# A change to a kernel

A Trainium2 kernel in Tile for eight cores. Each change is traced through the code before it is run; then its result is given, and at the end why.

## The inputs

From the reference program:

~~~python
D_MODEL = 1024
BATCH = 1
SEQ = 1024
DEPTH = 1
CTX_LEN = 256
GRID_W = 64
HEAD_DIM = 64
BRANCH_WIDTH = 512
N_BRANCH = 3
A_HEADS = 8
A_KV_HEADS = 2
WINDOW = 128
B_HEADS = 8
B_KV_HEADS = 2
C_HEADS = 4
C_DK = 128
C_DV = 128
CHUNK = 64
BLOCK = 128
D_FF = 2816
CONV_W = 3
ROPE_THETA = 10000.0
AXIS_ROPE_DIM = HEAD_DIM // 2
N_MOD = 6
EPS = 1e-6
NEG_BIG = -1e30
PROJ_SIZES = (A_HEADS * HEAD_DIM, A_KV_HEADS * HEAD_DIM, A_KV_HEADS * HEAD_DIM,
              B_HEADS * HEAD_DIM, B_KV_HEADS * HEAD_DIM, B_KV_HEADS * HEAD_DIM,
              C_HEADS * C_DK, C_HEADS * C_DK, C_HEADS * C_DK, C_HEADS * C_DV, C_HEADS * C_DV,
              N_BRANCH * D_MODEL)
PROJ_WIDTH = sum(PROJ_SIZES)
kernel_name = 'hybrid_gated_swa_axial_hgrn2_dit'
_drawn_inputs = setup_float32
def setup_float32(seed: int = 0) -> dict:
    key = jax.random.key(0)
    ks = jax.random.split(key, 22)
    nrm = lambda k, shape, s: jax.random.normal(k, shape, jnp.float32) * s
    L = DEPTH
    return {
        'x': nrm(ks[0], (BATCH, SEQ, D_MODEL), 1.0),
        'c': nrm(ks[1], (BATCH, D_MODEL), 1.0),
        'ctx': nrm(ks[2], (BATCH, CTX_LEN, D_MODEL), 1.0),
        'c_ctx': nrm(ks[3], (D_MODEL,), 1.0),
        'w_mod': nrm(ks[4], (L, D_MODEL, N_MOD * D_MODEL), 0.5 * D_MODEL ** -0.5),
        'b_mod': nrm(ks[5], (L, N_MOD * D_MODEL), 0.02),
        'norm_mix': 1.0 + nrm(ks[6], (L, D_MODEL), 0.05),
        'norm_ffn': 1.0 + nrm(ks[7], (L, D_MODEL), 0.05),
        'w_in': nrm(ks[8], (L, D_MODEL, PROJ_WIDTH), D_MODEL ** -0.5),
        'sink_a': nrm(ks[9], (L, A_HEADS), 0.5),
        'qn_b': 1.0 + nrm(ks[10], (L, HEAD_DIM), 0.05),
        'kn_b': 1.0 + nrm(ks[11], (L, HEAD_DIM), 0.05),
        'lb_fwd': nrm(ks[12], (L, C_HEADS * C_DK), 1.0),
        'lb_bwd': nrm(ks[13], (L, C_HEADS * C_DK), 1.0),
        'gn_c': 1.0 + nrm(ks[14], (L, C_DV), 0.05),
        'w_branch': nrm(ks[15], (L, N_BRANCH, BRANCH_WIDTH, D_MODEL), BRANCH_WIDTH ** -0.5),
        'w_out': nrm(ks[16], (L, D_MODEL, D_MODEL), D_MODEL ** -0.5),
        'w_up': nrm(ks[17], (L, D_MODEL, 2 * D_FF), D_MODEL ** -0.5),
        'w_dw': nrm(ks[18], (L, CONV_W, 2 * D_FF), CONV_W ** -0.5),
        'b_dw': nrm(ks[19], (L, 2 * D_FF), 0.02),
        'w_down': nrm(ks[20], (L, D_FF, D_MODEL), D_FF ** -0.5),
        'norm_final': 1.0 + nrm(ks[21], (D_MODEL,), 0.05),
    }
def setup_float32(seed=0):
    import zlib
    import numpy as np
    out = dict(_drawn_inputs(seed))
    spreads = {}
    factors = {'ctx': 4.834,
     'b_mod': 2.888,
     'norm_mix': 6.753,
     'norm_ffn': 3.6,
     'sink_a': 8.0,
     'qn_b': 8.0,
     'kn_b': 8.0,
     'gn_c': 8.0,
     'b_dw': 22.115}
    for name, (base, spread) in spreads.items():
        noise = np.random.default_rng([zlib.crc32(name.encode()), seed]).standard_normal(out[name].shape)
        drawn = base * np.exp(spread * noise) if base else spread * noise
        out[name] = jnp.asarray(drawn.astype(out[name].dtype))
    for name, factor in factors.items():
        out[name] = (out[name] * factor).astype(out[name].dtype)
    return out
def setup_inputs():
    return {k: jnp.asarray(v).astype(jnp.bfloat16) for k, v in setup_float32(0).items()}
~~~

## The kernel

This version passes the check below. Parts that the changes do not touch are left out, as marked.

~~~python
import numpy as np
import ml_dtypes
from contextlib import ExitStack
from concourse import mybir
import concourse.bass as bass
from concourse.libnrt import PhysicalAddress, logical_to_physical_core_id, get_dma_mask_from_physical
BF = mybir.dt.bfloat16
F32 = mybir.dt.float32
I32 = mybir.dt.int32
U8 = mybir.dt.uint8
AF = mybir.ActivationFunctionType
OP = mybir.AluOpType
AX = mybir.AxisListType
G8 = [list(range(8))]
EPS = 1e-6
def input_shard_spec():
    ax = ("core_a", "core_b", "hbm")
    return {"x": (None, ax, None), "ctx": (None, ax, None)}
def _tables():
    p = np.arange(128)
    ident = (p[:, None] == p[None, :]).astype(np.float32)
    anti = (p[:, None] + p[None, :] == 127).astype(np.float32)
# ... lines 23 to 26 left out
    B = 1
# ... lines 28 to 47 left out
def kernel(tc, ins, outs):
    with ExitStack() as es:
        _body(tc, ins, outs, es)
def _body(tc, ins, outs, es):
    nc = tc.nc
    T, SP = nc.tensor, nc.sync
# ... lines 54 to 57 left out
        def __init__(self, eng):
            self.eng = eng
        def __getattr__(self, n):
            f = getattr(self.eng, n)
            if n not in names:
                return f
            def g(*a, **k):
                i = f(*a, **k)
                return tc.keep_in_program_order(i) if hold[0] else i
            return g
    V, A, P = InOrder(nc.vector), InOrder(nc.scalar), InOrder(nc.gpsimd)
    act, tt, ts, stt = A.activation, V.tensor_tensor, V.tensor_scalar, V.scalar_tensor_tensor
    strict = [True]
    def pin(i):
        return tc.keep_in_program_order(i) if strict[0] else i
    def ptt(*a):
        return tc.keep_in_program_order(P.tensor_tensor(*a))
    def mm(*a, **k):
        return pin(T.matmul(*a, **k))
    def tr(*a):
        return pin(T.transpose(*a))
    def run(g, n=None):
        while n is None or n > 0:
            if next(g, 0) == 0:
                return
            n = None if n is None else n - 1
# ... lines 84 to 91 left out
    ps = es.enter_context(tc.psum_pool(name="ps", bufs=4))
    pa = es.enter_context(tc.psum_pool(name="pa", bufs=2))
    def pst(shape, dt=F32):
        return ps.tile(shape, dt, name="mm")
    def psh(shape, dt=F32):
        return pa.tile(shape, dt, name="hg")
    slots = {"KT": "s0", "Sall": "s3", "qhp": "s3", "mg": "s3", "xo": "s3", "fB": "s18", "xm": "s19", "X0": "s18", "X1": "s0", "X3": "s5",
             "E": "s19", "dSl": "s19", "Rm": "s17", "mr": "s17", "pay": "s5", "tg": "s5", "mgb": "s6", "qf": "s6",
             "mT": "s7", "kh2": "s7", "mgb1": "s8", "xmb": "s8", "gch": "s40", "dgm": "s40", "kh0": "s8", "h2T": "s9", "sc": "s9", "kls": "s11", "ch": "s11", "ob0": "s11", "ob1": "s15",
             "osend": "s12", "payc": "s12", "xhT": "s13", "vct": "s30", "kcs": "s30", "Kp": "s31", "yc": "s31", "kc": "s32", "VAl": "s32", "kl": "s15", "Sb": "s14", "gc": "s13", "xh": "s18", "cx": "s3", "junk0": "s14", "junk": "s14", "gfin": "s22",
             "qT0": "s20", "qT1": "s21", "kh1": "s22", "kh3": "s23"}
    def sb(shape, dt, name):
        return cp.tile(shape, dt, name=name, tag="t" + slots.get(name, "_" + name))
    KT = sb([128, 10, 4, 192], BF, "KT")
    VV = sb([128, 10, 4, 65], BF, "VV")
# ... lines 107 to 126 left out
    def send(i, dst, src, pat):
        kind = "rearrange" if "S f" in pat.split("->")[0] or "S e" in pat.split("->")[0] else "repeat"
        return i, dst, cc.remote_dma_broadcast_einops(dst, src, remote_sem=cc.sems[i], **{kind: pat})
    def wait(t_):
        cc.wait_inc(cc.sems[t_[0]], t_[2], acquire=[t_[1]])
    A2A, AG = "R p S f -> S p R f", "R p f -> S p R f"
    xt = sb([128, 1024], BF, "xt")
    cx = sb([32, 1024], BF, "cx")
    rows = sb([64, 128], BF, "rows")
    cbf = sb([128, 384], BF, "cbf")
    ident, anti, ones = cbf[:, 0:128], cbf[:, 128:256], cbf[:, 256:384]
    def rowload(eng, i, nm, n):
        src = ins[nm][:] if nm == "c_ctx" else ins[nm][0]
        eng.dma_start(out=rows[i:i + n], in_=src.rearrange("(a b) -> a b", b=128))
# ... lines 141 to 144 left out
    A.dma_start(out=xt[:], in_=ins["x"][0])
    P.dma_start(out=cx[:], in_=ins["ctx"][0])
    rowload(P, 0, "norm_mix", 8)
    rowload(P, 8, "norm_ffn", 8)
# ... lines 149 to 154 left out
    def wload(parts, shape=(128, 8, 512), w=None):
        w = wp.tile(list(shape), BF, name="w") if w is None else w
        for o, i in parts:
            dst = o(w)
            h = max(1, dst.shape[1] // 2)
            for lo, hi in ((0, h), (h, dst.shape[1])) if dst.shape[1] > 1 and len(parts) == 1 else ((0, dst.shape[1]),):
                ins_ = SP.dma_start(out=dst[:, lo:hi], in_=i[:, lo:hi])
                loads.append(ins_)
                if gate:
                    tc.add_manual_dep(ins_.ins, gate[0].ins.name, mybir.DependencyInfo(mybir.DependencyClass.Sync, mybir.DependencyReason.DATA), reason="halo first")
                if len(loads) > 3:
                    tc.add_manual_dep(ins_.ins, loads[-4].ins.name, mybir.DependencyInfo(mybir.DependencyClass.Sync, mybir.DependencyReason.DATA), reason="pace")
# ... lines 167 to 178 left out
    def later(out, in_):
        small.append(lambda: SP.dma_start(out=out, in_=in_))
# ... lines 181 to 189 left out
    def win(c0):
        return wload([(lambda w: w[:], w_in[:, :, c0:c0 + 512])])
# ... lines 192 to 213 left out
    def rstd_of(*a):
        h, hold[0] = hold[0], False
        r = rstd_(*a)
        hold[0] = h
        return r
    def rstd_(ss, n, name, np_=None, w=None):
        np_, w = np_ or ss.shape[0], w or ss.shape[1]
        def t_(sfx, dt=F32):
            return tp.tile([128, w], dt, name="r%d%s" % (w, sfx))[0:np_]
# ... lines 223 to 242 left out
    def rstd_sq(ss, name):
        t = sb([128, 2], F32, name)
        V.reduce_sum(t[:, 0:1], ss[:], axis=AX.X)
        act(t[:, 1:2], t[:, 0:1], AF.Sqrt, scale=1.0 / 1024, bias=epst[:])
        V.reciprocal(t[:, 0:1], t[:, 1:2])
        return t[:, 0:1]
# ... lines 249 to 255 left out
    def gather(dst, src, pat, **kw):
        pairs = [(dst, src)] if not isinstance(dst, list) else list(zip(dst, src))
        with tc.collective(replica_groups=G8, shared_outs=[d for d, _ in pairs], sems=len(pairs)) as cc:
            ns = [cc.remote_dma_broadcast_einops(d, s, remote_sem=r, **{kw.get("kind", "repeat"): pat}) for (d, s), r in zip(pairs, cc.sems)]
            for (d, s), r, n in zip(pairs, cc.sems, ns):
                cc.wait_inc(r, n, acquire=[d])
    def pms(*a):
        tc.keep_in_program_order(P.memset(*a))
# ... lines 264 to 268 left out
    E = sb([128, 8, 128], F32, "E")
# ... lines 270 to 294 left out
    ssc = sb([32, 1], F32, "ssc")
    act(junk[0:32], cx[:], AF.Square, accum_out=ssc[:])
    rx = rstd_of(ssx, 1024, "rx")
    rc = rstd_of(ssc, 1024, "rc")
    xh = sb([128, 1024], BF, "xh")
    ts(xh[:], xt[:], rx, None, OP.mult)
    ch = sb([32, 1024], BF, "ch")
    ts(ch[:], cx[:], rc, None, OP.mult)
    xp = pst([128, 8, 128], BF)
    for k in range(8):
# ... lines 305 to 316 left out
    tt(mods[:], mod_g[:].rearrange("p r (i c) -> p (r i) c", c=2), vecT[:, 16:32].unsqueeze(2).broadcast_to([128, 16, 2]), OP.add)
    s1 = sb([128, 8, 2], F32, "s1")
    stt(s1[:], mods[:, 8:16], 1.0, vecT[:, 0:8].unsqueeze(2).broadcast_to([128, 8, 2]), OP.add, OP.mult)
    hT = sb([128, 8, 160], BF, "hT")
    for k in range(8):
        ts(hT[:, k, 0:128], xhT[:, k, 0:128], s1[:, k, 0:1], mods[:, k, 0:1], OP.mult, OP.add)
        if k % 2:
            act(hT[:, k, 128:160], xhT[:, k, 128:160], AF.Identity, bias=mods[:, k, 1:2], scale=s1[:, k, 1:2])
        else:
            ts(hT[:, k, 128:160], xhT[:, k, 128:160], s1[:, k, 1:2], mods[:, k, 1:2], OP.mult, OP.add)
    zqs, qbs = {}, {}
    def qproj(br, w):
        z = pa.tile([128, 512], F32, name="acc")
        for k in range(8):
            mm(z[:], lhsT=hT[:, k, 0:128], rhs=w[:, k, :], start=k == 0, stop=k == 7)
        zqs[br] = z
    def qfin(br):
        rt = P.tensor_tensor if br == 0 else tt
        z = zqs[br]
        qn = tp.tile([128, 512], F32, name="qn", bufs=1)
# ... lines 337 to 343 left out
        qb = tp.tile([128, 8, 64], BF, name="qb", bufs=3)
# ... lines 345 to 347 left out
        a_ = tp.tile([128, 8, 64], F32, name="dg", bufs=1)
        b_ = tp.tile([128, 8, 64], F32, name="rpa", bufs=1)
        sw = src.rearrange("p h (a b) -> p h a b", b=2)[:, :, :, ::-1]
        rt(a_[:], src, tab[:, 0].unsqueeze(1).broadcast_to([128, 8, 64]), OP.mult)
        yield 1
        rt(b_[:].rearrange("p h (a b) -> p h a b", b=2), sw, tab[:, 1].rearrange("p (a b) -> p a b", b=2).unsqueeze(1).broadcast_to([128, 8, 32, 2]), OP.mult)
        yield 1
        rt(qb[:], a_[:], b_[:], OP.add)
        yield 1
    def qtrans(br, qb):
        qp = pst([64, 8, 128], BF)
        for h in range(8):
            tr(qp[:, h], qb[:, h], ident)
        act(qTs[br][0:64], qp[:], AF.Copy)
    def ssum64(src, n, np_):
        sq = tp.tile([128, 512], F32, name="sq", bufs=1)
        act(sq[0:np_, 0:n * 64], src, AF.Square)
        ss = tp.tile([128, 8], F32, name="ss8")
        V.reduce_sum(ss[0:np_, 0:n], sq[0:np_, 0:n * 64].rearrange("p (a b) -> p a b", b=64), axis=AX.X)
        return ss
    def fproj(dr, w):
        for h in range(4):
# ... lines 370 to 372 left out
            th = tp.tile([128, 160], F32, name="thf")
# ... lines 374 to 380 left out
    kvp = pa.tile([128, 512], F32, name="acc")
    for k in range(8):
        mm(kvp[:], lhsT=hT[:, k, 0:128], rhs=wkv[:, k, :], start=k == 0, stop=k == 7)
    kvc = pa.tile([128, 512], F32, name="acc")
# ... lines 385 to 396 left out
    for t_, i in ((tq, 0), (tk, 1)):
        sw = qkn[:, i].rearrange("p (a b) -> p a b", b=2)[:, :, ::-1]
        tc.keep_in_program_order(P.tensor_tensor(t_[:, 1, 0], t_[:, 0, 0], qkn[:, i], OP.mult))
        tc.keep_in_program_order(P.tensor_tensor(t_[:, 1, 1].rearrange("p (a b) -> p a b", b=2), t_[:, 0, 1].rearrange("p (a b) -> p a b", b=2), sw, OP.mult))
    for t_ in aug:
        pms(t_, 0.0)
# ... lines 403 to 406 left out
    ka = tp.tile([128, 256], F32, name="ka", bufs=1)
    act(ka[:, 0:128], kvp[:, 0:128], AF.Copy)
    sq = tp.tile([128, 512], F32, name="sq", bufs=1)
# ... lines 410 to 416 left out
    rpa = tp.tile([128, 512], F32, name="rpa", bufs=1)
    rpb = tp.tile([128, 512], F32, name="rpb", bufs=1)
# ... lines 419 to 428 left out
    kcn = tp.tile([128, 512], F32, name="qn", bufs=1)
# ... lines 430 to 433 left out
    n0 = send(0, Rf, payF, A2A)
    Kp = sb([64, 4, 192], BF, "Kp")
    kt = pst([64, 4, 128], BF)
    for i in range(4):
        tr(kt[:, i], kk[:, i], ident)
    act(Kp[:, :, 0:128], kt[:], AF.Copy)
    kt = pst([64, 8, 32], BF)
    for i in range(8):
        tr(kt[:, i], kc[:, i], ident[0:32, 0:32])
    act(Kp[:, :, 128:160], kt[:, 0:4], AF.Copy)
    act(Kp[:, :, 160:192], kt[:, 4:8], AF.Copy)
    n3 = send(3, kvdst[0], Kp[:].rearrange("p a b -> p (a b)"), AG)
    n4 = send(4, kvdst[1], Vp[:].rearrange("p a b -> p (a b)"), AG)
    qhp = sb([128, 4, 8, 64], BF, "qhp")
    fB = sb([128, 7, 8, 64], BF, "fB")
    kl = sb([128, 8, 128], BF, "kl")
    kcx = sb([128, 8, 32], BF, "kcx")
    dirv = V.snap(pid_v % 2)
# ... lines 452 to 456 left out
    def cqp():
        for h in range(4):
            z = pst([128, 128])
            for k in range(8):
                mm(z[:], lhsT=wcq[:, k, h * 128:(h + 1) * 128], rhs=hT[:, k, 0:128], start=k == 0, stop=k == 7)
            th = tp.tile([128, 160], F32, name="thf")
            act(th[:, 0:128], z[:], AF.Tanh, scale=0.5)
            stt(pqv[:, 2 * h, 0:128], th[:, 0:128], 1.0, z[:], OP.add, OP.mult)
            V.tensor_copy(pqv[:, 2 * h + 1, 0:128], pqv[:, 2 * h, 0:128][:, ::-1])
    def ci1():
        z = pst([128, 512])
        for k in range(8):
            mm(z[:], lhsT=hT[:, k, 0:128], rhs=wci[:, k, :], start=k == 0, stop=k == 7)
        act(pay2[:, :, 0, 128:256], z[:].rearrange("p (h e) -> p h e", h=4), AF.Copy, scale=0.5)
    def ci2():
        z = pst([128, 512])
        mm(z[:], lhsT=anti, rhs=pay2[:, :, 0, 128:256], start=True, stop=True)
        act(pay2[:, :, 1, 128:256], z[:].rearrange("p (h e) -> p h e", h=4), AF.Copy)
        ns[1] = send(1, Rqv32, payQV, A2A)
    def ci3():
        z2 = pst([128, 512])
        for k in range(8):
            mm(z2[0:32], lhsT=hT[:, k, 128:160], rhs=wci[:, k, :], start=k == 0, stop=k == 7)
        act(payc2[:, :, 0], z2[0:32].rearrange("p (h e) -> p h e", h=4), AF.Copy, scale=0.5)
    def ci4():
        z2 = pst([128, 512])
        mm(z2[0:32], lhsT=anti[0:32, 96:128], rhs=payc2[:, :, 0], start=True, stop=True)
        act(payc2[:, :, 1], z2[0:32].rearrange("p (h e) -> p h e", h=4), AF.Copy)
        ns[2] = send(2, Rc[:], payc[:], A2A)
    kx, zl, S0s = {}, {}, []
    def lv(li):
        B = 1 << (li - 1)
        nb = 128 // (2 * B)
        v5 = lambda t_: t_.rearrange("p s (b h t) -> p s b h t", b=nb, h=2)
        return B, nb, v5, v5(Fl), v5(E[:])
    def f_init():
        wait(n0)
        ts(E[:], Fl, -1.0, 1.0, OP.mult, OP.add)
        act(kl[:], Fl, AF.Copy, scale=-1.0, bias=1.0)
    def f_k(li, on_pool=False):
        B, nb, v5, f5, k5 = lv(li)
        if B == 1:
            kx[li] = kl[:]
        else:
            kx[li] = kh[li % 4][:]
# ... lines 502 to 508 left out
    def f_f(li):
        B, nb, v5, f5, k5 = lv(li)
        if nb > 1:
            tt(f5[:, :, :, 1], f5[:, :, :, 1], f5[:, :, :, 0, B - 1:B].broadcast_to([128, 8, nb, B]), OP.mult)
        else:
            tt(f5[:, :, 0, 1], f5[:, :, 0, 1], f5[:, :, 0, 0, B - 1:B].broadcast_to([128, 8, B]), OP.mult)
    def q_lv(li):
        B, nb, v5, f5, k5 = lv(li)
        pk = lambda t_: t_.rearrange("p s (b t) -> p s b t", b=nb)
        tt(pk(qhp[:, li % 4]), v5(qv)[:, :, :, 1], pk(fB[:, li - 1]), OP.mult)
    def s_lv(li):
        kx_, qx = (kl[:], qv) if li == 0 else (kx[li], qhp[:, li % 4])
        if li < 6:
            n = 16 if li else 32
# ... lines 523 to 550 left out
    def sc_diag():
        for b in range(4):
            c = slice(32 * b, 32 * b + 32)
            P.tensor_copy(sc[c, :, c], sct[c])
# ... lines 555 to 557 left out
    def k_last():
        act(kh[0][:], E[:], AF.Copy)
    def q_last():
        P.tensor_tensor(qf[:], qv, Fl, OP.mult)
    def k_tr():
        kp_ = pst([128, 8, 128], BF)
        for s in range(8):
            tr(kp_[:, s], kh[0][:, s], ident)
        act(kls[:], kp_[:], AF.Copy)
    def d_s():
        for hf in range(2):
            z = pst([128, 4, 128])
            for s in range(4):
                mm(z[:, s], lhsT=kls[:, hf * 4 + s], rhs=vv[:, hf * 4 + s], start=True, stop=True)
            V.tensor_copy(dSl[:, hf * 4:hf * 4 + 4], z[:])
# ... lines 573 to 603 left out
    Sb = sb([128, 8, 128], BF, "Sb")
    def scan():
        V.tensor_copy(Sall[:, bass.ds(order[0], 1)], S0s[0][:].unsqueeze(1))
        for i in range(7):
            d, d1 = order[i], order[i + 1]
            stt(Sall[:, bass.ds(d1, 1)].rearrange("p a b -> p (a b)"), Sall[:, bass.ds(d, 1)].rearrange("p a b -> p (a b)"),
                Fl[:, bass.ds(d, 1), 127:128].rearrange("p a b -> p (a b)"), dSl[:, bass.ds(d, 1)].rearrange("p a b -> p (a b)"), OP.mult, OP.add)
        act(Sb[:, 0:4], Sall[:, 0:4], AF.Copy)
        V.tensor_copy(Sb[:, 4:8], Sall[:, 4:8])
    def o_out():
        for hf in range(2):
            z = pst([128, 4, 128])
            for s in range(4):
                sl = hf * 4 + s
                mm(z[:, s], lhsT=sc[:, sl], rhs=vv[:, sl], start=True, stop=False)
                mm(z[:, s], lhsT=qf[:, sl], rhs=Sb[:, sl], start=False, stop=True)
            act(osend[:, hf * 4:hf * 4 + 4], z[:], AF.Copy)
# ... lines 621 to 624 left out
    def attn_k():
        P.tensor_copy(kcl[0:64], KT[0:64, 1:9, :, 128:160].rearrange("p r a b -> p a r b"))
        P.tensor_copy(vct[:], KT[0:64, 1:9, :, 160:192].rearrange("p r a b -> p a r b"))
    def attn_v():
        vps = pst([128, 2, 4, 64], BF)
        for j in range(2):
            for i in range(4):
                tr(vps[:, j, i], vct[:, i, 4 * j:4 * j + 4].rearrange("p a b -> p (a b)"), ident[0:64, 0:64])
        act(Vc[:, :, :, 0:64], vps[:], AF.Copy)
    pv = V.snap(pid_v + 0)
    def attn_l():
        for g in range(2):
            V.tensor_copy(KAl[0:64, g], KT[0:64, bass.ds(pv, 3), g, 0:128])
        V.tensor_copy(VAl[:], VV[:, bass.ds(pv, 3), 0:2, :])
# ... lines 639 to 674 left out
    def x_gen(br, g):
# ... lines 676 to 684 left out
        y = pa.tile([128, 4, 65], F32, name="acc")
# ... lines 686 to 693 left out
        def scores(c):
            kx, vx, mk = chunks[c]
            z = pst([128, 4, 128])
            mm(z[:], lhsT=kx, rhs=qT[:, 4 * g:4 * g + 4], start=True, stop=mk is None)
            if mk is not None:
                mm(z[:], lhsT=mk, rhs=ident.unsqueeze(1).broadcast_to([128, 4, 128]), start=False, stop=True)
            pt = tp.tile([128, 4, 128], BF, name="pt", bufs=3)
            act(pt[:], z[:], AF.Exp)
            zs.append(pt)
# ... lines 703 to 708 left out
            for i in range(4):
                mm(y[:, i], lhsT=zs[c][:, i], rhs=chunks[c][1], start=(c == 0 and i == 0), stop=(c == n - 1 and i == 3), skip_group_check=True)
        den = tp.tile([128, 4], F32, name="den")
        if br == 0:
            tt(den[:], y[:, :, 64], esk[:, 4 * g:4 * g + 4], OP.add)
        else:
            V.tensor_copy(den[:], y[:, :, 64])
        rin = tp.tile([128, 4], F32, name="rin")
        V.reciprocal(rin[:], den[:])
        tt(yall[br][:, g * 256:(g + 1) * 256].rearrange("p (h d) -> p h d", h=4), y[:, :, 0:64], rin[:].unsqueeze(2).broadcast_to([128, 4, 64]), OP.mult)
    gc = sb([128, 512], F32, "gc")
    tg = sb([128, 6, 512], BF, "tg")
    gch = sb([128, 128], F32, "gch")
    tc.keep_in_program_order(P.tensor_scalar(gch[:], gnr[:], 0.5, None, OP.mult))
    def gates():
        for n_, i in enumerate((-1, 4, 5, 2, 3, 0, 1)):
            w = wcg if i < 0 else wgt[i]
            z = pa.tile([128, 512], F32, name="acc") if n_ < 3 else pst([128, 512])
            for k in range(8):
                mm(z[:], lhsT=hT[:, k, 0:128], rhs=w[:, k, :], start=k == 0, stop=k == 7)
                if k == 3:
                    yield 1
            if i >= 0:
                act(tg[:, i], z[:], AF.Tanh, scale=0.5)
            else:
                th = tp.tile([128, 512], F32, name="sq", bufs=1)
                act(th[:], z[:], AF.Tanh, scale=0.5)
                stt(gc[:], th[:], 1.0, z[:], OP.add, OP.mult)
                gcv = gc[:].rearrange("p (h e) -> p h e", h=4)
                P.tensor_tensor(gcv, gcv, gch[:].unsqueeze(1).broadcast_to([128, 4, 128]), OP.mult)
            yield 1
    mod2 = sb([128, 32], F32, "mod2")
    s4 = sb([128, 8], F32, "s4")
    mod_s2 = sb([128, 4], F32, "mod_s2")
    dwT = sb([128, 4, 44], F32, "dwT")
    def mod_a():
        mp = pst([128, 4])
        for i in range(4):
            for k in range(8):
                mm(mp[:, i:i + 1], lhsT=wm25[:, k, i * 128:(i + 1) * 128], rhs=scT[:, 0, k:k + 1], start=k == 0, stop=k == 7)
        V.tensor_copy(mod_s2[:], mp[:])
        ns[6] = send(6, mod_g2[:], mod_s2[:], AG)
    def mod_b():
        tt(mod2[:], mod_g2[:].rearrange("p a b -> p (a b)"), vecT[:, 32:64], OP.add)
        stt(s4[:], mod2[:, 16:24], 1.0, vecT[:, 8:16], OP.add, OP.mult)
    def ffn_v():
        for i in range(2):
            z = pst([128, 88], BF)
            tr(z[:], dwr[i][:], ident[0:88, 0:88])
            act(dwT[:, 2 * i:2 * i + 2].rearrange("p a b -> p (a b)"), z[:], AF.Copy)
        P.tensor_scalar(dwT[:, :, 0:22], dwT[:, :, 0:22], 0.5, None, OP.mult)
    mrs = []
    def rows_():
        mr = sb([128, 1536], F32, "mr")
        mrs.append(mr)
        m2b = mr[:, 1024:1536].bitcast(BF)
        for name, col0, scale in ((0, 0, 0.5), (1, 24, 1.0)):
            dg = tp.tile([128, 8, 128], BF, name="dg", bufs=1)
            P.tensor_tensor(dg[:], ident.unsqueeze(1).broadcast_to([128, 8, 128]), mod2[:, col0:col0 + 8].unsqueeze(2).broadcast_to([128, 8, 128]), OP.mult)
            yield 1
            for j in range(2):
                z = pst([128, 512])
                mm(z[:], lhsT=ones, rhs=dg[:, 4 * j:4 * j + 4].rearrange("p a b -> p (a b)"), start=True, stop=True)
                act((mr if name else m2b)[:, j * 512:(j + 1) * 512], z[:], AF.Copy, scale=scale)
            yield 1
    wbr, wout = [], []
    wupv = ins["w_up"][0].rearrange("(k p) n -> p k n", p=128)
    wdv = ins["w_down"][0].rearrange("(k p) d -> p k d", p=128)
    fw = {}
    def ffw(nm, n_, w=None):
        if (nm, n_) not in fw:
            if nm == "U":
                fw[nm, n_] = wload([(lambda w: w[:, :, 0:256], wupv[:, :, n_ * 256:n_ * 256 + 256]),
                                    (lambda w: w[:, :, 256:512], wupv[:, :, 2816 + n_ * 256:2816 + n_ * 256 + 256])], (128, 8, 512), w)
            else:
                m = min(4, 22 - 4 * n_)
                fw[nm, n_] = wload([(lambda w: w[:, 0:m, :], wdv[:, 4 * n_:4 * n_ + m, :])], (128, 4, 1024), w)
        return fw[nm, n_]
    def wx(i):
        if i == 0:
            ffw("U", 0, sb([128, 8, 512], BF, "X0"))
        elif i == 1:
            for n_ in (("D", 0), ("U", 1), ("U", 2)):
                ffw(*n_)
        elif i == 2:
            x1 = sb([128, 2, 4096], BF, "X1")
            ffw("D", 1, x1[:, 0].rearrange("p (a b) -> p a b", a=4))
            ffw("U", 3, x1[:, 1].rearrange("p (a b) -> p a b", a=8))
        elif i == 3:
            ffw("U", 4)
        elif i == 4:
            ffw("D", 2)
        elif i == 5:
            ffw("U", 5, sb([128, 8, 512], BF, "X3"))
    def wl():
        for n in (2, 1, 0):
            wbr.append(wload([(lambda w: w[:], ins["w_branch"][0, n].rearrange("(k p) d -> p k d", p=128))], (128, 4, 1024)))
        wo = ins["w_out"][0].rearrange("(k p) d -> p k d", p=128)
        for j in range(2):
            wout.append(wload([(lambda w: w[:], wo[:, 4 * j:4 * j + 4, :])], (128, 4, 1024)))
    yc = sb([128, 512], BF, "yc")
    def yc_():
        zo = pst([128, 512])
        ov = orecv[:].rearrange("p (h d) e -> p h d e", d=2)
        mm(zo[:].rearrange("p (h e) -> p h e", h=4), lhsT=ident, rhs=ov[:, :, 0], start=True, stop=False)
        mm(zo[:].rearrange("p (h e) -> p h e", h=4), lhsT=anti, rhs=ov[:, :, 1], start=False, stop=True)
        osq = tp.tile([128, 512], F32, name="sq", bufs=1)
        act(osq[:], zo[:], AF.Square)
        sso = sb([128, 4], F32, "sso")
        V.reduce_sum(sso[:], osq[:].rearrange("p (h e) -> p h e", h=4), axis=AX.X)
        yg = tp.tile([128, 512], F32, name="rpa", bufs=1)
        tt(yg[:], zo[:], gc[:], OP.mult)
        ro = rstd_of(sso, 128, "ro")
        yield 1
        tt(yc[:].rearrange("p (h e) -> p h e", h=4), yg[:].rearrange("p (h e) -> p h e", h=4), ro.unsqueeze(2).broadcast_to([128, 4, 128]), OP.mult)
    mg = sb([128, 1024], F32, "mg")
    mgb1 = sb([128, 1024], BF, "mgb1")
    mgb = sb([128, 1024], BF, "mgb")
    def scale_out(i):
        w = wout[i // 2][:, 2 * (i % 2):2 * (i % 2) + 2]
        m2b = mrs[0][:, 1024:1536].bitcast(BF)
        tt(w, w, m2b.unsqueeze(1).broadcast_to([128, 2, 1024]), OP.mult)
    def merge(i, n, y):
        yp = pst([128, 4, 128], BF)
        for k in range(4):
            tr(yp[:, k], y[:, k * 128:(k + 1) * 128], ident)
        yT = tp.tile([128, 4, 128], BF, name="yT")
        act(yT[:], yp[:], AF.Copy)
        yield 1
        for j in range(2):
            z = pst([128, 512])
            for k in range(4):
                mm(z[:], lhsT=yT[:, k], rhs=wbr[i][:, k, j * 512:(j + 1) * 512], start=k == 0, stop=k == 3)
            sl = slice(j * 512, (j + 1) * 512)
            if i == 0:
                stt(mg[:, sl], tg[:, 2 * n + j], 1.0, z[:], OP.add, OP.mult)
            else:
                tmp = tp.tile([128, 512], F32, name="rpb", bufs=1)
                stt(tmp[:], tg[:, 2 * n + j], 1.0, z[:], OP.add, OP.mult)
                P.tensor_tensor(mgb1[:, sl], mg[:, sl], tmp[:], OP.add)
            yield 1
    zout = []
    def warm(n, z):
        for _ in range(n):
            mm(z[:, 0:512], lhsT=ident, rhs=xt[:, 0:512], start=True, stop=True)
    def merge_a():
        zz = [psh([128, 512]) for _ in range(2)]
        yTs = []
        for h in range(2):
            yp = (pa.tile([128, 2, 128], BF, name="acc") if h else pst([128, 2, 128], BF))
            for k in range(2):
                tr(yp[:, k], yall[0][:, (2 * h + k) * 128:(2 * h + k + 1) * 128], ident)
            yT = tp.tile([128, 2, 128], BF, name="yT")
            act(yT[:], yp[:], AF.Copy)
            if h == 0:
                yield 1
                act(warmq[:, 0:1], epst[:], AF.Sqrt)
            else:
                mts = [pst([128, 4, 128]) for _ in range(2)]
                for i in range(8):
                    mm(mts[i // 4][:, i % 4], lhsT=mgb1[:, i * 128:(i + 1) * 128], rhs=ident, start=i % 4 == 0, stop=False, skip_group_check=True)
                zout.extend(mts + [pst([128, 512]), pst([128, 256])])
                for j in range(2):
                    mm(zout[2 + j][:], lhsT=ident, rhs=xt[:, (0, 512)[j]:(512, 768)[j]], start=True, stop=False)
            for j in range(2):
                for k in range(2):
                    mm(zz[j][:], lhsT=yT[:, k], rhs=wbr[2][:, 2 * h + k, j * 512:(j + 1) * 512], start=h + k == 0, stop=h + k == 2)
                if h == 1:
                    sl = slice(j * 512, (j + 1) * 512)
                    stt(mgb[:, sl], tg[:, j], 1.0, zz[j][:], OP.add, OP.mult)
            yield 1
    mk = {}
    def lazy(nm):
        mk_ = {"s0": lambda: s_gen(1, 0), "s1": lambda: s_gen(1, 1), "s2": lambda: s_gen(0, 0), "s3": lambda: s_gen(0, 1),
               "x0": lambda: x_gen(1, 0), "x1": lambda: x_gen(1, 1), "x2": lambda: x_gen(0, 0), "x3": lambda: x_gen(0, 1),
               "cx": ctx_gen, "g": gates, "yc": yc_, "rw": rows_, "m0": lambda: merge(0, 2, yc), "m1": lambda: merge(1, 1, yall[1]), "m2": merge_a}
        if nm in mk_ and nm not in mk:
            mk[nm] = mk_[nm]()
        return mk.get(nm)
    def osnd():
        wait(send(7, orecv[:], osend[:], "R p S f -> S p R f"))
    def step(t_):
        nm = t_.split(":")[0]
        ar = int(t_.split(":")[1]) if ":" in t_ else None
        if lazy(nm) is not None:
            run(mk[nm], ar or 1)
        elif nm in ("K", "Kp"):
            f_k(ar, nm == "Kp")
        elif nm == "QP":
            qproj(ar, (waq, wbq)[ar])
            mk["q%d" % ar] = qfin(ar)
        elif nm == "QT":
            qtrans(ar, qbs[ar])
        elif nm == "W":
            wait({0: n0, 3: n3, 4: n4}.get(ar) or ns[ar])
        else:
            f_ = {"cq": cqp, "c1": ci1, "c2": ci2, "c3": ci3, "c4": ci4, "F0": f_init, "F": f_f, "Q": q_lv, "L": s_lv, "E": e_lv, "dg": sc_diag, "kl": k_last,
                  "ql": q_last, "kt": k_tr, "dS": d_s, "scan": scan, "o": o_out, "osnd": osnd, "ak": attn_k, "av": attn_v, "al": attn_l,
                  "sw": scale_out, "ma": mod_a, "mb": mod_b, "fv": ffn_v, "wl": wl, "wx": wx}[nm]
            f_() if ar is None else f_(ar)
    seq = """QP:1 cq q1 F0 K:1 c1 F:1 q1 c2 q1:3 W:3 W:4 ak c3 K:2 F:2 QT:1 c4 QP:0 K:3 q0 F:3 W:1 W:2 s0 Kp:4 Q:1 L:0 Q:2 L:1 E:0 F:4 s0 g Kp:5 L:2 E:1 Q:3 g s0 L:3 E:2 F:5 Kp:6 Q:4 g s0 L:4 E:3 F:6 K:7 Q:5 g s0 L:5 E:4 F:7 kl cx ql q0:3 Q:6 g s0 L:6 E:5 Q:7 wx:0 g s0 L:7 s0 av E:6 E:7 s0:9 kt g s1 x0 s1 x0 g dg s1 x0 dS s1 x0 g cx s1 x0 QT:0 s1 x0 cx s1 x0 s1:9 scan x0 g x0 ma al x0 g s2 x0 s2 o osnd x0 g x0:9 x1 s2 x1 s2 x1 g s2 x1 s2:9 x1 s3 g:2 wl wx:1 x1 s3 x1 W:6 mb s3 x1 s3 rw x1 yc s3:9 x1 rw x1 rw yc x1 fv rw x1 x2 x1:9 sw:0 wx:2 m0 x2 sw:1 m0 x2 m0 wx:3 sw:2 x2 m1 x2 sw:3 m1 x2:9 x3 m1 wx:4 x3 m2 x3 x3:9 m2:9 wx:5"""
    for t_ in seq.split():
        step(t_)
    m5r = mrs[0][:, 0:1024]
    gfin = sb([128, 1024], BF, "gfin")
    A.dma_start(out=gfin[:], in_=ins["norm_final"][:].unsqueeze(0).broadcast_to([128, 1024]))
    junk = sb([128, 1024], BF, "junk")
    mT = sb([128, 8, 128], BF, "mT")
    xm = sb([128, 1024], F32, "xm")
    ssm = sb([128, 4], F32, "ssm")
    mts = zout[0:2]
    zq = [zout[2], zout[3], psh([128, 256])]
    cols = [slice(0, 512), slice(512, 768), slice(768, 1024)]
    wz = pa.tile([128, 512], F32, name="acc")
    mm(zq[2][:], lhsT=ident, rhs=xt[:, cols[2]], start=True, stop=False)
    warm(1, wz)
    for h in range(2):
        for k in range(4):
            mm(mts[h][:, k], lhsT=mgb[:, (4 * h + k) * 128:(4 * h + k + 1) * 128], rhs=ident, start=False, stop=k == 3, skip_group_check=True)
        act(mT[:, 4 * h:4 * h + 4], mts[h][:], AF.Copy)
    warm(1, wz)
    xmb = sb([128, 1024], BF, "xmb")
    for j, c in enumerate(cols):
        for k in range(8):
            mm(zq[j][:], lhsT=mT[:, k], rhs=wout[k // 4][:, k % 4, c], start=False, stop=k == 7)
        if j == 0:
            V.tensor_copy(xm[:, c], zq[0][:])
            act(junk[:, c], xm[:, c], AF.Square, accum_out=ssm[:, 0:1])
            V.tensor_copy(xmb[:, c], xm[:, c])
        else:
            act(junk[:, c], zq[j][:], AF.Square, accum_out=ssm[:, j:j + 1])
            if j == 1:
                V.tensor_copy(xmb[:, c], zq[j][:])
    warm(5, wz)
    rmt = sb([128, 2], F32, "rm")
    V.reduce_sum(rmt[:, 0:1], ssm[:, 0:3], axis=AX.X)
    V.tensor_copy(xmb[:, cols[2]], zq[2][:])
    act(rmt[:, 1:2], rmt[:, 0:1], AF.Sqrt, scale=1.0 / 1024, bias=epst[:])
    act(warmq[:, 0:1], epst[:], AF.Tanh)
    V.reciprocal(rmt[:, 0:1], rmt[:, 1:2])
    dgm = sb([128, 128], BF, "dgm")
    ts(dgm[:], ident, rmt[:, 0:1], None, OP.mult)
    h2T = sb([128, 8, 130], BF, "h2T")
    zh = pst([128, 8, 2])
    for k in range(8):
        mm(zh[:, k], lhsT=xmb[:, k * 128:(k + 1) * 128], rhs=dgm[:, 0:128:127], start=True, stop=True)
    hps = [pst([128, 4, 128]) for _ in range(2)]
    for k in range(8):
        mm(hps[k // 4][:, k % 4], lhsT=xmb[:, k * 128:(k + 1) * 128], rhs=dgm[:], start=True, stop=True)
    hal_s = sb([128, 2, 8], BF, "hal_s")
    zt = sb([128, 8, 2], F32, "zt")
    tt(zt[:], zh[:], s4[:].unsqueeze(2).broadcast_to([128, 8, 2]), OP.mult)
    tt(hal_s[:].rearrange("p c k -> p k c"), zt[:], mod2[:, 8:16].unsqueeze(2).broadcast_to([128, 8, 2]), OP.add)
    wait(send(8, hald, hal_s[:].rearrange("p a b -> p (a b)"), AG))
    gate.append(cc.last_trigger)
    for k in range(4):
        ts(h2T[:, k + 4, 1:129], hps[1][:, k], s4[:, k + 4:k + 5], mod2[:, 12 + k:13 + k], OP.mult, OP.add)
        act(h2T[:, k, 1:129], hps[0][:, k], AF.Identity, bias=mod2[:, 8 + k:9 + k], scale=s4[:, k:k + 1])
    for j in (1, 2):
        act(xm[:, cols[j]], zq[j][:], AF.Copy)
    warm(5, wz)
    ces.close()
    pv2 = V.snap(pid_v + 2)
    V.tensor_copy(h2T[:, :, 0], hal[:, bass.ds(pv, 1), 1].rearrange("p a b -> p (a b)"))
    V.tensor_copy(h2T[:, :, 129], hal[:, bass.ds(pv2, 1), 0].rearrange("p a b -> p (a b)"))
    dn = [pa.tile([128, 512], F32, name="acc") for _ in range(2)]
    st = {}
    def up(i):
        wu = ffw("U", i // 2)
        if i % 4 == 0:
            ffw("D", i // 4)
        us = [psh([128, 130]), pst([128, 130])]
        if i:
            mid(i - 1)
        cv = tp.tile([128, 2, 128], F32, name="pt", bufs=3)
        cv2 = tp.tile([128, 2, 128], F32, name="qb", bufs=3)
        for a in (1, 0):
            for k in range(8):
                mm(us[a][:], lhsT=wu[:, k, a * 256 + (i % 2) * 128:a * 256 + (i % 2) * 128 + 128], rhs=h2T[:, k, :], start=k == 0, stop=k == 7)
        for a in (1, 0):
            c = a * 22 + i
            act(cv[:, a], us[a][:, 1:129], AF.Identity, bias=dwT[:, 3, c:c + 1], scale=dwT[:, 1, c:c + 1])
            stt(cv2[:, a], us[a][:, 0:128], dwT[:, 0, c:c + 1], cv[:, a], OP.mult, OP.add)
            stt(cv[:, a], us[a][:, 2:130], dwT[:, 2, c:c + 1], cv2[:, a], OP.mult, OP.add)
        st[i] = cv
        tg_ = tp.tile([128, 128], F32, name="tgf", bufs=3)
        act(tg_[:], cv[:, 1], AF.Tanh, scale=0.5)
        st[i] = (cv, tg_)
    def mid(i):
        cv, tg_ = st[i]
        sg = tp.tile([128, 128], F32, name="sgf", bufs=3)
        stt(sg[:], tg_[:], 1.0, cv[:, 1], OP.add, OP.mult)
        ab = tp.tile([128, 128], BF, name="ab", bufs=3)
        (P.tensor_tensor if i < 21 else tt)(ab[:], sg[:], cv[:, 0], OP.mult)
        st[i] = ab
    def down(i):
        for j in range(2):
            mm(dn[j][:], lhsT=st[i][:], rhs=fw["D", i // 4][:, i % 4, j * 512:(j + 1) * 512], start=i == 0, stop=i == 21)
    for i in range(22):
        up(i)
        if 2 <= i < 20:
            down(i - 2)
    act(warmq[:, 1:2], epst[:], AF.Sqrt)
    down(18)
    down(19)
    mid(21)
    pieces = [slice(0, 256), slice(256, 512), slice(512, 1024)]
    evs = [wp.tile([128, 4, 1024], BF, name="w") for _ in range(2)]
    fcc = es.enter_context(tc.collective(replica_groups=G8, shared_outs=[e[:] for e in evs], sems=6))
    pieces = [slice(0, 256), slice(256, 512), slice(512, 1024)]
    parts = [(par, pieces[j], j, slice(0, pieces[j].stop - pieces[j].start)) for par, j in ((1, 0), (1, 1), (0, 0), (1, 2), (0, 1), (0, 2))]
    down(20)
    down(21)
    hold[0] = strict[0] = False
    xo = sb([128, 1024], F32, "xo")
    xg = sb([128, 256], F32, "xg")
    sso2 = sb([128, 4], F32, "sso2")
    q4 = [slice(q * 256, q * 256 + 256) for q in range(4)]
    hold[0] = True
    for q in range(4):
        tt(xo[:, q4[q]], dn[q // 2][:, (q % 2) * 256:(q % 2) * 256 + 256], m5r[:, q4[q]], OP.mult)
        if q < 2:
            P.tensor_tensor(xo[:, q4[q]], xo[:, q4[q]], xm[:, q4[q]], OP.add)
        else:
            tt(xo[:, q4[q]], xo[:, q4[q]], xm[:, q4[q]], OP.add)
    P.tensor_tensor(xg[:], xo[:, q4[1]], gfin[:, q4[1]], OP.mult)
    for q in (0, 2, 1):
        act(junk[:, q4[q]], xo[:, q4[q]], AF.Square, accum_out=sso2[:, q:q + 1])
    stt(junk[:, q4[3]], xo[:, q4[3]], 1.0, xo[:, q4[3]], OP.mult, OP.mult, accum_out=sso2[:, 3:4])
    rf = rstd_sq(sso2, "rf")
    ob = [sb([128, p_.stop - p_.start], BF, "ob%d" % j) for j, p_ in enumerate(pieces)]
    stt(ob[0][:], xo[:, q4[0]], rf, gfin[:, q4[0]], OP.mult, OP.mult)
    act(ob[1][:], xg[:], AF.Copy, scale=rf)
    stt(ob[2][:], xo[:, 512:1024], rf, gfin[:, 512:1024], OP.mult, OP.mult)
    hold[0] = False
    ov = outs[0][0].rearrange("(r p) d -> p r d", p=128)
    for arm in tc.SwitchCoreId([mybir.EngineType.Pool, mybir.EngineType.SP], n=512):
        rank = arm.logical % 8
        root = PhysicalAddress.from_phys(logical_to_physical_core_id(arm.logical - rank, arm.node_id_4), node_id=arm.node_id_4)
        core = [logical_to_physical_core_id(arm.logical - rank + r_, arm.node_id_4) for r_ in range(8)]
        mask = [get_dma_mask_from_physical(c, core[0]) for c in core]
        if rank:
            for i, (par, cols, j, part) in enumerate(parts):
                if par == rank % 2:
                    fcc.remote_dma(evs[par][:, rank // 2, cols], ob[j][:, part], remote_sem=fcc.sems[i], pid=root.pnc, routing_id=root.rid,
                                   dma_engine_mask=mask[rank])
        else:
            fcc.wait_entry_barrier(synchronizes=[])
            for j, p_ in enumerate(pieces):
                SP.dma_start(out=ov[:, 0, p_], in_=ob[j][:])
            for i, (par, cols, j, part) in enumerate(parts):
                lo = 1 - par
                got = evs[par][:, lo:4, cols]
                fcc.wait_inc(fcc.sems[i], sum(m.bit_count() for m in mask[2 * lo + par::2]), acquire=[got])
                SP.dma_start(out=ov[:, 2 * lo + par::2, cols], in_=got)
~~~

## The check

Each version is built for the chip and then run in the instruction-level simulator with its race detector on. The run must end, and the outputs must be finite and agree with the reference within bounds. A version can fail by a data race, a semaphore race, a deadlock, NaN or inf, wrong values, a read of memory that it has not written, or a refusal by the build. The simulator fills memory that was never written with NaN and refuses most reads of bytes that still belong to an earlier tile. Tile gives a tile its slot at its first write; tiles of one tag take their slots in the order in which the code first writes them, while other ready work may be reordered; a deadlock over slots is found when the kernel is built.

## Change 1, to the kernel above

~~~diff
--- before.py
+++ after.py
@@ -906,7 +906,7 @@
                   "ql": q_last, "kt": k_tr, "dS": d_s, "scan": scan, "o": o_out, "osnd": osnd, "ak": attn_k, "av": attn_v, "al": attn_l,
                   "sw": scale_out, "ma": mod_a, "mb": mod_b, "fv": ffn_v, "wl": wl, "wx": wx}[nm]
             f_() if ar is None else f_(ar)
-    seq = """QP:1 cq q1 F0 K:1 c1 F:1 q1 c2 q1:3 W:3 W:4 ak c3 K:2 F:2 QT:1 c4 QP:0 K:3 q0 F:3 W:1 W:2 s0 Kp:4 Q:1 L:0 Q:2 L:1 E:0 F:4 s0 g Kp:5 L:2 E:1 Q:3 g s0 L:3 E:2 F:5 Kp:6 Q:4 g s0 L:4 E:3 F:6 K:7 Q:5 g s0 L:5 E:4 F:7 kl cx ql q0:3 Q:6 g s0 L:6 E:5 Q:7 wx:0 g s0 L:7 s0 av E:6 E:7 s0:9 kt g s1 x0 s1 x0 g dg s1 x0 dS s1 x0 g cx s1 x0 QT:0 s1 x0 cx s1 x0 s1:9 scan x0 g x0 ma al x0 g s2 x0 s2 o osnd x0 g x0:9 x1 s2 x1 s2 x1 g s2 x1 s2:9 x1 s3 g:2 wl wx:1 x1 s3 x1 W:6 mb s3 x1 s3 rw x1 yc s3:9 x1 rw x1 rw yc x1 fv rw x1 x2 x1:9 sw:0 wx:2 m0 x2 sw:1 m0 x2 m0 wx:3 sw:2 x2 m1 x2 sw:3 m1 x2:9 x3 m1 wx:4 x3 m2 x3 x3:9 m2:9 wx:5"""
+    seq = """QP:1 cq q1 F0 K:1 c1 F:1 q1 c2 q1:3 W:3 W:4 ak c3 K:2 F:2 K:3 QT:1 c4 QP:0 q0 F:3 W:1 Q:1 L:0 L:1 W:2 Kp:4 F:4 s0 Q:2 E:0 s0 g Kp:5 L:2 E:1 Q:3 g s0 L:3 E:2 F:5 Kp:6 Q:4 g s0 L:4 E:3 F:6 K:7 Q:5 g s0 L:5 E:4 F:7 q0:3 kl cx ql Q:6 L:6 g s0 E:5 Q:7 wx:0 g s0 L:7 s0 av E:6 s0:9 kt g s1 E:7 x0 g x0 s1 dg s1 x0 dS s1 x0 g x0 cx s1 x0 QT:0 s1 x0 cx s1 s1:9 x0 x0 ma al x0 g scan x0 g s2 x0 s2 o osnd x0:9 g x1 s2 x1 s2 x1 g s2 x1 s2:9 x1 s3 g:2 s3 wl wx:1 x1 x1 W:6 mb s3 x1 s3 rw x1 yc s3:9 x1 rw x1 rw yc x1 fv rw x1 x2 x1:9 m0 x2 sw:0 wx:2 m0 x2 sw:1 wx:3 sw:2 m0 x2 m1 x2 sw:3 m1 x2:9 x3 m1 x3 wx:4 m2 x3 x3:9 m2:9 wx:5"""
     for t_ in seq.split():
         step(t_)
     m5r = mrs[0][:, 0:1024]
~~~

### Trace

1. The diff has one hunk: the string `seq`. No helper, shape, tag or semaphore number changes. Among the moves are:
   - `K:3` goes ahead of `QT:1`.
   - `W:1 Q:1 L:0 L:1` goes ahead of `W:2 Kp:4 F:4 s0`, with `Q:2 E:0` after them.
   - `q0:3` goes ahead of `kl`, and `L:6` ahead of `g s0 E:5`.
   - `E:7` goes after `s0:9 kt g s1`, and `scan` after `ma al x0 g`.
   - One `x0:9` goes ahead of `g`, and one `s3` ahead of `wl`.
   - The first `m0` goes ahead of `sw:0 wx:2`, `wx:3 sw:2` ahead of the third `m0`, and `wx:4` after an `x3`.

2. Does a level of the recurrence see the wrong `Fl`? Both strings give K1 F1 K2 F2 K3 F3 K4 F4 K5 F5 K6 F6 K7 F7, then `kl` and `ql`. Between F2 and K3 nothing touches `Fl`. The recurrence order is identical.

3. Are `kh[li % 4]` and `qhp[:, li % 4]` overwritten too soon?
   - First trips: Q:1 fills qhp 1 and L:1 reads it; Q:5 reuses index 1 later.
   - Q:2 now follows L:1, and L:2 follows Q:2.
   - Middle: K:6 and Q:6 reuse index 2 after L:2.
   - Last: `kl` rewrites kh[0] after L:4. L:6 reads kh[2] and qhp 2 directly after Q:6. Q:7 writes qhp 3 after L:3, and L:7 follows.

   Each write comes after the last reader.

4. Is received data read before its wait? `q_lv` and `s_lv(0)` name `qv`, which arrives with send 1, and `W:1` precedes `Q:1`. `W:2` covers `Rc`. The printed head of `s_lv` takes only `kl`, `qv`, `kx` and `qhp`; the rest of `s_lv` is left out. `ns[2]` is set in `c4`, still earlier than `W:2`. Each send has its own semaphore `cc.sems[i]`, so moving one wait past another cannot let increments be confused.

5. Can later evacuation exhaust PSUM? `L:0` and `L:1` are now both open across an `s0`, as are `L:5` and `L:6` across `g s0`. At most two levels are open at once: E:0 precedes L:2, E:4 precedes L:6, E:6 follows L:7. `s_lv`, `e_lv` and `s_gen` are partly left out, so their tile tags are not printed. If a level uses one `psh` tile, two fit in `bufs=2`. If it uses `pst`, two of four slots remain for transients. No printed line demands more.

6. With `E:7` late, L:7's tile lives across `kt`, `g` and `s1`. Six `g` calls finish the three `acc` gates before that, so the seventh opens a `pst` bank. `kt` needs one bank and evacuates at once, before that `g`. With one L:7 bank and one gate bank, two remain. `dg` still follows E:7, and `o` reads `sc` after both.

7. The gate's half accumulation stays open over `ma` (g 9 to g 10) and over `o` and `x0:9` (g 11 to g 12). Does another `start=True` clear its bits? The Trainium skill states that the first matmul of a group clears a whole 2 KiB bank over its quadrants, so sharing a bank would be fatal. Every other tile is a separate live PSUM tile in a padded bank. The gate's bits survive.

8. Is `scan` late for anything? `S0s` comes from `cx`, called three times before it as earlier; `ctx_gen` is partly left out. `dS` precedes it, and `o` reads `Sb` after it. `mg` takes tag `s3` only in `m0`, long after. `al` still precedes `s2`. `fB` (tag `s18`) is last read in Q:7, ahead of `wx:0`, which first writes `X0` there.

9. Generator counts: `q0` gets 1+3 steps in both; `g` totals 15 in both; `s0` runs 8 before `av`; `yc` runs twice before `m0`. `m0` and `m1` get three each, matching three yields. `rw` reaches its second call before `sw:0`, so `m2b` exists. The first `m2` reads columns 0:256 of `yall[0]`, done by `x2:9`.

10. `wx:3` now asks for a `w` tile while the third `m0` still has to read `wbr[0]`. Is this a slot cycle? The load is `SP.dma_start`, not pinned. If it needs that slot, it sits on SP until the matmuls of `m0` finish. Those need `yT`, `wbr[0]`, a `pst` bank and `tg`, none of which depends on U4. The next `w` tile is in `wx:4`, after `m1`. Pace edges point to earlier loads only. No cycle forms.

11. Nothing printed fails. The riskiest new access is U4's load ahead of the last `wbr[0]` read, closed by the unpinned `SP.dma_start` and by `m0` needing nothing from it. Next is PSUM occupancy with both early levels open, where unseen lines leave some doubt. The forecast is a pass.

Verdict before the run: it passes the check (chance of passing: 82 in 100).

### Result

The version passed the check.

## Why change 1 passed

A near version deadlocked:

~~~text
concourse.bass_interp.DeadlockException: Deadlock detected!
Tile mm_1817 (needed by I-1818, InstMatmult from kernel.py::76) is waiting for a slot of tag 'mm' (without tag= or offset=, a tile's tag is its name) of pool 'ps' (bufs=4); all of that tag's slots are held by mm_1794, mm_1795, mm_1804, mm_1805.
If the tiles on a line above must be live at the same time, raise bufs= for their tag or give some of them another tag.
Core 0, ins I-1819, InstMatmult from kernel.py::76 deadlocked waiting for instruction I-1818, InstMatmult from kernel.py::76 to start in instruction I-1819
[cut]
~~~

From that version to this one:

~~~diff
--- before.py
+++ after.py
@@ -907,5 +907,5 @@
                   "sw": scale_out, "ma": mod_a, "mb": mod_b, "fv": ffn_v, "wl": wl, "wx": wx}[nm]
             f_() if ar is None else f_(ar)
-    seq = """QP:1 cq q1 F0 K:1 c1 F:1 q1 c2 q1:3 W:3 W:4 ak c3 K:2 F:2 K:3 QT:1 c4 QP:0 q0 F:3 W:1 Q:1 L:0 L:1 W:2 F:4 s0 Kp:4 E:0 Q:2 s0 g Kp:5 L:2 E:1 Q:3 g s0 L:3 E:2 F:5 Kp:6 Q:4 g s0 L:4 E:3 F:6 K:7 Q:5 g s0 L:5 E:4 F:7 q0:3 kl cx L:6 ql Q:6 g s0 E:5 Q:7 wx:0 g s0 L:7 s0 av E:6 s0:9 kt g s1 E:7 x0 g x0 s1 dg s1 x0 dS s1 x0 g al x0 cx s1 x0 QT:0 s1 s1 x0 cx s1:9 x0 ma x0 g scan x0 g s2 x0 s2 o osnd x0 x0:9 g x1 s2 x1 s2 x1 g s2 x1 s2:9 x1 s3 g:2 s3 wl wx:1 x1 x1 W:6 mb s3 x1 s3 rw x1 yc s3:9 x1 rw x1 rw yc x1 fv rw x1 x2 x1:9 m0 x2 sw:0 wx:2 m0 x2 sw:1 wx:3 sw:2 m0 x2 m1 x2 sw:3 m1 x2:9 x3 m2 x3 m1 wx:4 m2:9 wx:5 x3 x3:9"""
+    seq = """QP:1 cq q1 F0 K:1 c1 F:1 q1 c2 q1:3 W:3 W:4 ak c3 K:2 F:2 K:3 QT:1 c4 QP:0 q0 F:3 W:1 Q:1 L:0 L:1 W:2 Kp:4 F:4 s0 Q:2 E:0 s0 g Kp:5 L:2 E:1 Q:3 g s0 L:3 E:2 F:5 Kp:6 Q:4 g s0 L:4 E:3 F:6 K:7 Q:5 g s0 L:5 E:4 F:7 q0:3 kl cx ql Q:6 L:6 g s0 E:5 Q:7 wx:0 g s0 L:7 s0 av E:6 s0:9 kt g s1 E:7 x0 g x0 s1 dg s1 x0 dS s1 x0 g x0 cx s1 x0 QT:0 s1 x0 cx s1 s1:9 x0 x0 ma al x0 g scan x0 g s2 x0 s2 o osnd x0:9 g x1 s2 x1 s2 x1 g s2 x1 s2:9 x1 s3 g:2 s3 wl wx:1 x1 x1 W:6 mb s3 x1 s3 rw x1 yc s3:9 x1 rw x1 rw yc x1 fv rw x1 x2 x1:9 m0 x2 sw:0 wx:2 m0 x2 sw:1 wx:3 sw:2 m0 x2 m1 x2 sw:3 m1 x2:9 x3 m1 x3 wx:4 m2 x3 x3:9 m2:9 wx:5"""
     for t_ in seq.split():
         step(t_)
~~~

The riskiest order is at the end of `seq`. Within its second item, `m2:9`, `merge_a` takes `mts` (two `pst` tiles), then `zout.extend(mts + [pst([128, 512]), pst([128, 256])])`: four tiles of tag `mm`, all of `bufs=4`. They stay held until the tail after `seq`, which finishes and reads them. So no later item of `seq` may need a `pst` tile. Here `x3 x3:9 m2:9 wx:5` finishes attention first; only weight loads follow.

The near version ends `m2:9 wx:5 x3 x3:9`. Its message lists holders `mm_1794`, `mm_1795`, `mm_1804`, `mm_1805`; the gap of eight numbers fits the eight `mgb1` matmuls between the two pairs. The waiting `mm_1817`, with matmuls I-1818 and I-1819, is likely `z = pst([128, 4, 128])` in `scores` and its mask matmul. Pinned program order puts the tail behind that matmul, so the slots cannot be freed. The deciding rule, four slots and four holders, comes from code and message.

The near order has more faults, not run, among them: `m2:9` transposes `yall[0]` columns 256:512 before `x3` has finished them, and `L:6` precedes `Q:6`, so level 6 takes its query from `qhp[:, 2]`, last filled by `Q:2`. The passing string has `Q:6 L:6` and `x3:9 m2:9`.

On a chip. No chip run of this version is shown, and a pass in the simulator leaves that open.

The trace in hindsight. Step 9 came nearest: it placed the first `m2` after `x2:9`. It left out the second item, `m2:9`, which needs columns 256:512 from `x3` and takes all four `mm` slots; steps 5 to 7 and 10 do not cover that. The riskiest place was therefore missed, though change 1 leaves the closing `m2 x3 x3:9 m2:9 wx:5` as it was, and step 3 did check that Q:6 precedes L:6. Recounted: `g` 15 calls, `s0` 8 before `av`, `cx` 3 before `scan`, `m0` and `m1` 3 each all hold. Steps 5 and 6 rested on unprinted tile tags in `s_lv`, `e_lv` and `s_gen`; step 10 on an unprinted `wp` slot count. The pass settles, for this build, the open doubts about PSUM slots and the early U4 load.

To carry over. When items of a hand-written issue order move, find the step that keeps every slot of a PSUM tag until after the sequence, and check that each item needing that tag, or filling what that step reads, is finished before it.
